# A change to a kernel

A Trainium2 kernel in raw Bass. Each change is traced through the code before it is run; then its result is given, and at the end why.

## The inputs

From the reference program:

~~~python
D_MODEL = 2048
BATCH = 1
SEQ = 256
DEPTH = 1
DEC_BATCH = 8
DEC_SEQ = 8
PAST_LEN = 256
PAGE_SIZE = 128
N_HEADS = 16
HEAD_DIM = D_MODEL // N_HEADS
KV_HEADS = 4
Q_PER_KV = N_HEADS // KV_HEADS
IDX_HEADS = 16
IDX_DIM = 64
TOPK_MAX = 256
Q_BLOCK = 64
N_BUCKETS = 32
MAX_DISTANCE = 128
HG_EXPAND = 128
HG_HEADS = D_MODEL // HG_EXPAND
HG_DK = HG_EXPAND
HG_DV = D_MODEL // HG_HEADS
HG_CHUNK = 32
MEM_LEN = 256
X_HEADS = 4
X_HEAD_DIM = D_MODEL // X_HEADS
D_FF = 11 * D_MODEL // 4
CONV_W = 3
EPS = 1e-6
A_WIDTH = N_HEADS * HEAD_DIM
KV_WIDTH = KV_HEADS * HEAD_DIM
B_WIDTH = HG_HEADS * HG_DV
HG_KWIDTH = HG_HEADS * HG_DK
MERGE_WIDTH = A_WIDTH
MIX_SIZES = (A_WIDTH, KV_WIDTH, KV_WIDTH, IDX_HEADS * IDX_DIM, IDX_HEADS, IDX_DIM,
             HG_KWIDTH, HG_KWIDTH, B_WIDTH, B_WIDTH, MERGE_WIDTH, MERGE_WIDTH)
MIX_WIDTH = sum(MIX_SIZES)
kernel_name = 'hybrid_dsa_hgrn2_memxattn_convffn_step'
~~~

The reference program's inputs, by name, type and shape:

~~~text
x_prompt: float32 [1, 256, 2048]
x_sample: float32 [8, 8, 2048]
mem_prompt: float32 [1, 256, 2048]
cache_k: float32 [1, 20, 128, 4, 128]
cache_v: float32 [1, 20, 128, 4, 128]
cache_idx_k: float32 [1, 20, 128, 64]
cache_mem_k: float32 [1, 8, 256, 4, 512]
cache_mem_v: float32 [1, 8, 256, 4, 512]
state_hgrn: float32 [1, 8, 16, 128, 128]
state_conv: float32 [1, 8, 2, 5632]
page_table: int32 [8, 2]
rel_bias: float32 [32, 16]
hg_lb: float32 [2, 2048]
g_pre_mix: float32 [1, 2048]
w_in: float32 [1, 2048, 16464]
hg_norm: float32 [1, 2048]
w_out: float32 [1, 2048, 2048]
g_post_mix: float32 [1, 2048]
g_pre_x: float32 [1, 2048]
g_mem: float32 [1, 2048]
w_xq: float32 [1, 2048, 2048]
w_xk: float32 [1, 2048, 2048]
w_xv: float32 [1, 2048, 2048]
w_xo: float32 [1, 2048, 2048]
g_post_x: float32 [1, 2048]
g_pre_ffn: float32 [1, 2048]
w_up: float32 [1, 2048, 11264]
conv_w: float32 [1, 3, 5632]
conv_b: float32 [1, 5632]
w_down: float32 [1, 5632, 2048]
g_post_ffn: float32 [1, 2048]
~~~

## The kernel

This version passes the check below. Parts that the changes do not touch are left out, as marked.

~~~python
import math
from contextlib import ExitStack
import numpy as np
import concourse.bass as bass
from concourse import mybir
FP32 = mybir.dt.float32
FP32R = mybir.dt.float32r
I32 = mybir.dt.int32
ALU = mybir.AluOpType
ACT = mybir.ActivationFunctionType
AX = mybir.AxisListType
P = 128
D = 2048
KD = D // P
SEQ = 256
DB, DT = 8, 8
NS = DB * DT
T = SEQ + NS
MEM = 256
# ... lines 20 to 23 left out
KVH, QPK, H = 4, 4, 16
IDX = 64
# ... lines 26 to 36 left out
ARENA = 53184 - R * KD * P - KD * T
# ... lines 38 to 49 left out
def parameter_rows(A):
    vec = [(0, 16 * i, A[n]) for i, n in enumerate(("g_pre_mix", "hg_norm", "g_post_mix", "g_pre_x", "g_mem",
# ... lines 52 to 57 left out
for _name, _cols in (("ident", 128), ("ones", 128), ("level", 6 * 32), ("blocks", 128), ("room", 960), ("causal", 512),
# ... lines 59 to 63 left out
def shape_constants():
# ... lines 65 to 69 left out
    put("ident", np.eye(P))
# ... lines 71 to 75 left out
    for i, l in enumerate(FINE):
# ... lines 77 to 118 left out
def hybrid_layer(nc, A, O, const_dram):
    ctx = ExitStack()
    with ctx:
        def sem(name):
            return ctx.enter_context(nc.semaphore(name))
# ... lines 124 to 129 left out
        arena = ctx.enter_context(nc.sbuf_tensor("arena", [P, ARENA], FP32))
# ... lines 131 to 136 left out
        top = [0]
        def take(*shape):
            n = int(np.prod(shape))
            a = arena[:, top[0]:top[0] + n]
# ... lines 141 to 154 left out
        def bank(i, n=1):
            return psum[:, 512 * i:512 * (i + n)]
        consts = take(NCONST)
        def const(name, rows=P):
            o, n = CONST[name]
            return consts[0:rows, o:o + n]
        ident, ones = const("ident"), const("ones")
# ... lines 162 to 176 left out
        dist_sb = arena[:, SQ_AT + 64:SQ_AT + 64 + NDIST]
        rel_sb = arena[:, SQ_AT + 64 + NDIST:SQ_AT + 64 + NDIST + H]
# ... lines 179 to 182 left out
        MIX = top[0]
        x_raw = arena[:, MIX + 1024:MIX + 1024 + KD * T].rearrange("p (k t) -> p k t", t=T)
        kT = take(KVH, T)
        vN = take(3, 512)
        sel_p = take(2, SEQ)
        sel_s = take(T)
        key_out = take(3, 512)
        ik_out = take(3, IDX)
# ... lines 191 to 196 stand in the diff
        w_ik_lo = alias("w_index_low", arena_at + 4 * C0, KD, 80)
        w_ik_hi = alias("w_index_high", arena_at + 4 * top[0], KD, 80)
        top[0] += KD * 80
        ik_dup = arena[:, C0:C0 + DB * NPG * 2 * IDX].rearrange("p (n o d) -> p n o d", n=DB * NPG, o=2)
        score = take(2, SEQ)
        relu_s = take(2, L_S)
        assert top[0] <= SPLIT_AT
        top[0] = C0 + 2 * KD * 80
# ... lines 205 to 207 left out
        ik_page = key_out.rearrange("p a b -> p (a b)")[:, 0:DB * NPG * IDX].rearrange("p (n d) -> p n d", n=DB * NPG)
        top[0] = X_AT
        ikd = take(T)
# ... lines 211 to 222 left out
        top[0] = C0
# ... lines 224 to 226 left out
        M_HI = SPLIT_AT + KD * (T - MEM)
        m_hi = alias("m_high", arena_at + 4 * M_HI, KD, MEM)
        top[0] = X_AT
# ... lines 230 to 237 left out
        top[0] = CONST["causal"][0]
        ktp = take(KVH, PAST)
# ... lines 240 to 242 left out
        top[0] = BASE
# ... lines 244 to 247 left out
        top[0] = MIX
# ... lines 249 to 274 left out
        top[0] = CONST["causal"][0]
# ... lines 276 to 280 left out
        top[0] = BASE
        qx = take(KD, T)
        top[0] = MIX + KD * T
# ... lines 284 to 287 left out
        top[0] = CONST["level"][0]
        kxT = take(3, XH, MEM)
        px = take(2, MEM)
        smx2 = take(10, 4)
        assert top[0] <= NCONST
        top[0] = MIX
# ... lines 294 to 297 left out
        kx_slot.append(arena[:, SPLIT_AT + KD * T:SPLIT_AT + KD * T + 2 * D].rearrange("p (m d) -> p m d", m=2))
        top[0] = SPLIT_AT
        pxm = take(2, 4, 2 * P)
        pp = take(2, XH, MEM)
        ppT = take(2, 2 * SEQ)
        assert top[0] <= SPLIT_AT + KD * T
        top[0] = BASE
        yT = take(FT, T)
        top[0] = BASE + 3 * D
        conv_rows = take(FF)
        assert top[0] <= BASE + FT * T
        top[0] = CONST["level"][0]
# ... lines 310 to 314 left out
        top[0] = BASE + FT * T
# ... lines 316 to 329 left out
        top[0] = BASE
        x_sample = take(D)[0:NS]
        y_part = take(4, 512)[0:NS]
        x_prompt = arena[:, X_AT:X_AT + 2 * D].rearrange("p (m d) -> p m d", m=2)
# ... lines 334 to 338 left out
        S = {n: sem(n) for n in """
            xT_saved xT_back rows_loaded0 rows_loaded1 rows_loaded2 rows_loaded3 ident_loaded xh_saved const_loaded
            par_loaded pages_loaded extra_loaded ikpage_loaded rel_loaded slab_used bank_free act_step dve_step
            small_in small_out sumsq_done setup_mm setup_evac x_T x_evac rows_act h_ready m_T m_evac x_read ik_evac
            idx_zero iw_evac idx_mm idx_free page_T page_evac dup_ready iqs_ready sidx_mm sidx_relu sidx_sum selected
            out_T out_evac out_sent memo_sent bias_stored bias_loaded bm_ready s_mm s_read s_max s_exp s_prob p_T
# ... lines 345 to 353 left out
        N = type("Semaphores", (), S)
# ... lines 355 to 362 left out
        V_ITEM = [(1, 64), (2, 64), (3, 48), (4, 32), (1, 80), (2, 80), (3, 64), (1, 96)]
# ... lines 364 to 370 left out
        B_IQ, B_K, B_V, B_QQ, B_MEM = 0, 8, 12, 16, 32
# ... lines 372 to 382 left out
        FREE = -2
        Y_CUT, Y_PARTS = 6, (1, 2, 4, 5)
        OUT_BANKS = (3, 4, 5, 6, 7, 0)
        OUT_UNITS = [(q, m) for q in range(3) for m in range(3)] + [(3, 2), (3, 0), (3, 1)]
        OUT_DVE = [u for u, (q, m) in enumerate(OUT_UNITS) if m < 2]
        OUT_ACT = [u for u, (q, m) in enumerate(OUT_UNITS) if m == 2]
        ATT_S = float(P) ** -0.5
        X_S = float(512) ** -0.5
# ... lines 391 to 402 stand in the diff
        mem_v = A["cache_mem_v"][0].rearrange("b (m p) h d -> b p m (h d)", p=P)
        hg_in = A["state_hgrn"][0].rearrange("b h c v -> h c b v")
        hg_out_s = O["new_hgrn_sample"][0].rearrange("b h c v -> h c b v")
        hg_out_p = O["new_hgrn_prompt"][0, 0]
        iq_cols = iq_s.rearrange("p b (j t) -> p b j t", t=DT)
        row_of_token = ident.rearrange("p (i h t) -> p h i t", h=4, t=DT)[:, 0:2]
        ROWS_AT, TURN_AT = [H + 2 * b + 1 for b in range(DB)], [H + 2 * b + 2 for b in range(DB)]
        def two_back(it, per, g):
# ... lines 411 to 413 left out
        def _(sp):
            for m, (_, rows) in enumerate(TOK):
                sp.dma_start(x_rows[0:rows, m, :], x_rows_of[m]).then_inc(rows_loaded[m], 16)
            for g, r0, src in parameter_rows(A)[8:]:
                sp.dma_start(par_rows[r0:r0 + src.shape[0], g, :], src).then_inc(N.par_loaded, 16)
            def slab(s, j, src):
                sp.wait_ge(N.slab_used, s - (R - 1))
                sp.dma_start(ring[:, j], src).then_inc(slab_ready[j], 16)
# ... lines 422 to 434 left out
            stretch(B_QQ, 16, w_in, O_Q)
# ... lines 436 to 442 left out
            with sp.Fori(0, NHG // 2) as it:
                for e in range(2):
                    for g, col in enumerate((O_HF, O_HQ, O_HI, O_HG, O_GA, O_GB)):
# ... lines 446 to 457 left out
            def kx_load(i, src):
                slot, _ = kx_item(i)
                sp.dma_start(kx_slot[slot], src).then_inc(kx_loaded[slot], 16)
# ... lines 461 to 473 left out
            for b in (0, 2, 1, 3, 4, 5, 6, 7):
# ... lines 475 to 480 left out
                slot, _ = V_ITEM[b]
# ... lines 482 to 500 left out
            for q in range(4):
                c = slice(q * 512, (q + 1) * 512)
                sp.wait_ge(N.xo_edve, 2 * q + 2)
                sp.dma_start(O["y_prompt"][0].rearrange("(m p) d -> p m d", p=P)[:, :, c], x_prompt[:, :, c])\
# ... lines 505 to 507 left out
        def _(pe):
            mm, tr = nc.tensor.matmul, nc.tensor.transpose
# ... lines 510 to 529 left out
            def by_chunks(s0, tiles, lo, hi_ready, lo_ready, b0=0):
# ... lines 531 to 547 left out
                if b0 == 0:
                    pe.wait_ge(N.bank_free, s0 + FREE)
# ... lines 550 to 569 left out
            def project_split(s0, tiles, lo, split, count):
# ... lines 571 to 576 left out
                with pe.Fori(1, tiles // R) as it:
                    for j in range(R):
                        pe.wait_ge(N.bank_free, it * R + s0 + j + FREE - 1)
                        three_products(j, it * R + s0 - B_SPLIT + j + 1, lo, split, count).then_inc(N.slab_used, 1)
            def rows_T(m):
                rows = TOK[m][1]
                pe.wait_ge(rows_loaded[m], 16)
                for q in range(4):
# ... lines 585 to 587 left out
                    for c in range(4):
                        f = 4 * q + c
                        last = tr(bank(2 + i % 6)[:, c * rows:(c + 1) * rows], x_rows[0:rows, m, f * P:(f + 1) * P],
                                  ident[0:rows, 0:rows])
# ... lines 592 to 597 left out
            for g, rows in enumerate(PAR_ROWS):
                last = tr(bank(0)[:, g * P:g * P + rows], par_rows[0:rows, g, :], ident[0:rows, 0:rows])
            last.then_inc(N.setup_mm, 1)
            def roots():
                pe.wait_ge(N.x_evac, 12)
                pe.wait_ge(N.small_in, 3)
                for m, (t0, rows) in enumerate(TOK):
                    last = mm(bank(7)[:, t0:t0 + rows], ones[0:rows], diag[0:rows, m, 0:rows], start=True, stop=True)
# ... lines 606 to 615 left out
            def tile(n):
                if n < R:
                    pe.wait_ge(N.x_evac, 11 + n)
                else:
                    pe.wait_ge(N.bank_free, n - 1 + FREE)
# ... lines 621 to 623 left out
            def memory_T(groups):
                pe.wait_ge(N.rows_act, KD + 2)
                for g in groups:
                    if g >= 4:
                        pe.wait_ge(N.m_evac, g - 3)
                    for c in range(2):
                        for m in range(2):
                            at, f = (2 * c + m) * P, 2 * g + c
                            last = tr(bank(3 + g % 4)[:, at:at + P], m_rows[:, m, f * P:(f + 1) * P], ident)
# ... lines 633 to 641 left out
            def index_weights():
                pe.wait_ge(N.ik_evac, 3)
                pe.wait_ge(N.setup_evac, 2)
                for m in range(2):
                    tr(bank(7)[:, m * H:(m + 1) * H], iwT[0:H, m * P:(m + 1) * P], ident[0:H, 0:H])
                mm(bank(7)[:, 64:64 + NS], const("heads_of", H), iwT[0:H, SEQ:T], start=True, stop=True)\
                    .then_inc(N.setup_mm, 1)
            def index_scores(n):
# ... lines 650 to 654 left out
                for hp in range(2):
                    rows = slice(64 * hp, 64 * hp + 64)
                    last = mm(bank(2 + 2 * (n % 2) + hp)[:, 0:kk], iqT[rows, j, qt * P:(qt + 1) * P], ikd[rows, 0:kk],
                              start=True, stop=True)
                last.then_inc(N.idx_mm, 1)
            def values_T(j):
                pe.wait_ge(N.bank_free, B_V + j + 1 + FREE)
# ... lines 662 to 665 left out
                for m, (t0, rows) in enumerate(TOK):
                    last = tr(bank(7)[0:rows, m * P:(m + 1) * P], vT[:, j, t0:t0 + rows], ident)
                last.then_inc(N.v_T, 1)
            def index_pages():
                pe.wait_ge(N.idx_free, 16)
                pe.wait_ge(N.dup_ready, 1)
                for i in range(4):
                    for q in range(4):
                        last = tr(bank(2 + i)[:, q * P:(q + 1) * P], ik_dup[:, 4 * i + q].rearrange("p a d -> p (a d)"),
                                  ident)
                    last.then_inc(N.page_T, 1)
            def sample_scores(b):
                pe.wait_ge(N.page_evac, 5)
                pe.wait_ge(N.iqs_ready, 2)
                if b >= 2:
                    pe.wait_ge(N.sidx_relu, b - 1)
                else:
                    pe.wait_ge(N.v_evac, KVH)
                mm(bank(6 + b % 2)[:, 0:L_S], iq_s[:, b], ik_all[:, b], start=True, stop=True).then_inc(N.sidx_mm, 1)
            def sample_sum(b):
# ... lines 686 to 699 stand in the diff
                    pe.wait_ge(N.rel_loaded, 16)
                    pe.wait_ge(N.const_loaded, 16)
                    mm(bank(7)[0:H, 0:NDIST], rel_sb[0:NB, :], const("dist", NB), start=True, stop=True)\
                        .then_inc(N.setup_mm, 1)
            memory_T(range(4))
            index_keys()
            memory_T(range(4, 8))
            for n in range(B_K, B_MEM):
# ... lines 708 to 710 left out
                if B_V + 1 <= n <= B_V + KVH:
                    values_T(n - B_V - 1)
# ... lines 713 to 715 left out
                if n == B_QQ + 1:
                    index_pages()
                if n == B_QQ + 2:
                    sample_scores(0)
                    sample_scores(1)
                if B_QQ + 3 <= n <= B_QQ + 8:
                    sample_sum(n - B_QQ - 3)
                    sample_scores(n - B_QQ - 1)
# ... lines 724 to 731 stand in the diff
                lo = w_lo[:, j].rearrange("p k n -> p (k n)").rearrange("p (k n) -> p k n", n=512)
                if j == 0:
                    pe.wait_ge(N.bank_free, B_MEM + n + FREE)
                if n < R:
                    pe.wait_ge(N.side_low, n + 2)
                pe.wait_ge(N.slab_hi, B_MEM - B_SPLIT + n + 1)
                for k in range(R):
                    for m in (m_hi, m_lo):
# ... lines 740 to 748 left out
            def scores(u):
                if u >= 2:
                    pe.wait_ge(N.s_read, u - 1)
                b, kv = bank(2 + u % 2), kT[:, u // QPK]
                mm(b[:, 0:P], zq[:, u, 0:P], kv[:, 0:P], start=True, stop=True)
                mm(b[:, P:3 * P], zq[:, u, P:SEQ], kv[:, 0:SEQ], start=True, stop=True).then_inc(N.s_mm, 1)
            def prob_T(u):
# ... lines 756 to 758 left out
                for i in range(3):
                    last = tr(bank(4 + u % 2)[:, i * P:(i + 1) * P], prob[:, u % 2, i * P:(i + 1) * P], ident)
                last.then_inc(N.p_T, 1)
            def weigh(u):
# ... lines 763 to 765 left out
                o, c = bank(6 + u % 2), slice(u // QPK * P, (u // QPK + 1) * P)
                mm(o[:, 0:SEQ], vN[:, 0, c], probT[:, u % 2, 0:SEQ], start=True, stop=False)
                mm(o[:, P:SEQ], vN[:, 1, c], probT[:, u % 2, SEQ:384], start=False, stop=True).then_inc(N.pv_mm, 1)
            def page_T(b):
# ... lines 770 to 773 left out
                for i in range(2):
                    for hh in range(2):
                        for pg in range(NPG):
                            h = 2 * i + hh
                            last = tr(bank(2 + i)[:, (2 * hh + pg) * P:(2 * hh + pg + 1) * P],
                                      k_page[:, b % 2, pg, h * P:(h + 1) * P], ident)
                    last.then_inc(N.kt_T, 1)
            def sample_attention(b):
# ... lines 782 to 788 left out
                for h in range(KVH):
                    q4 = q_b[:, b % 2, 4 * h:4 * h + 4, :].rearrange("p g t -> p (g t)")
                    mm(s[32 * h:32 * h + 32, 0:PAST], q4, ktp[:, h, :], start=False, stop=False, skip_group_check=True)
                    last = mm(s[32 * h:32 * h + 32, PAST:T], q4, kT[:, h, SEQ:T], start=False, stop=True,
                              skip_group_check=True)
                last.then_inc(N.s_mm, 1)
            def sample_T(b):
                pe.wait_ge(N.s_prob, H + b + 1)
                pe.wait_ge(N.p_evac, H + b)
                for i in range(2):
                    tr(bank(5)[:, i * P:(i + 1) * P], prob[:, b % 2, i * P:(i + 1) * P], ident)
                tr(bank(5)[0:NS, 2 * P:3 * P], prob[:, b % 2, PAST:T], ident).then_inc(N.p_T, 1)
            def sample_weigh(b):
# ... lines 802 to 805 left out
                for pg in range(NPG):
                    for h in range(KVH):
                        mm(bank(6)[32 * h:32 * h + 32, 0:P], probT[:, b % 2, pg * P + 32 * h:pg * P + 32 * h + 32],
                           v_page[:, b % 2, pg, h * P:(h + 1) * P], start=pg == 0, stop=False, skip_group_check=True)
                for h in range(KVH):
                    last = mm(bank(6)[32 * h:32 * h + 32, 0:P], probT[0:NS, b % 2, 2 * P + 32 * h:2 * P + 32 * h + 32],
                              vN[0:NS, 2, h * P:(h + 1) * P], start=False, stop=True, skip_group_check=True)
                last.then_inc(N.pv_mm, 1)
            def sample_turn(b):
                pe.wait_ge(N.o_rows, b + 1)
                pe.wait_ge(N.o_evac, H + b)
                tr(bank(7)[:, 0:P], o_rows, ident).then_inc(N.pv_mm, 1)
# ... lines 818 to 849 left out
            def head(it, e, last_head=False):
                k1 = it * 2 + e + 1
                def tile(g):
                    n = 6 * e + g
                    pe.wait_ge(N.bank_free, it * 12 + B_HG + n + FREE - 1)
# ... lines 855 to 871 left out
                def fine_levels(out, count, groups):
                    for i in range(count):
                        kk, qq = (lev[:, FINE[i]], levq[:, FINE[i]]) if FINE[i] < LV else (f_k, hq)
                        for x in groups:
                            g, c = 32 * (x % 4), slice(32 * x, 32 * x + 32)
# ... lines 877 to 883 left out
                pe.wait_ge(N.bank_free, it * 12 + B_HG + 6 * e + 3 + FREE)
                for m, (t0, rows) in enumerate(TOK):
                    last = tr(bank(7)[0:rows, m * P:(m + 1) * P], vf[:, t0:t0 + rows], ident)
# ... lines 887 to 889 left out
                for b in range(2):
                    for g, l, at, w in ((0, 6, 224, 64), (1, 6, 224, 64), (2, 5, 192, 32), (0, 5, 192, 32)):
                        s0 = b * P + 32 * g
                        t0 = b * P + 64 if l == 6 else s0 + 32
                        mm(bank(2 + b)[32 * g:32 * g + 32, at:at + w], lev[:, l, s0:s0 + 32], levq[:, l, t0:t0 + w],
# ... lines 895 to 898 left out
                pe.wait_ge(N.v_evac, KVH + k1)
                for m, (t0, rows) in enumerate(TOK):
                    last = tr(bank(7)[0:rows, m * P:(m + 1) * P], ke[:, t0:t0 + rows], ident)
                last.then_inc(N.ke_T, 1)
                project_one(5)
                def states():
# ... lines 905 to 908 left out
                    for i in range(2):
                        r = slice(32 * i, 32 * i + 32)
# ... lines 911 to 949 left out
            def first_tiles(s0, i, in_hi, tiles):
# ... lines 951 to 959 left out
                pe.wait_ge(N.bank_free, s0 + FREE)
# ... lines 961 to 989 left out
                for j in range(R):
                    pe.wait_ge(N.bank_free, s0 + FREE + (j + 1 if j < 2 else R + j - 1))
                    three_products(j, R + n0 + j + 1, h_lo, N.h_low, KD * (i + 1)).then_inc(N.slab_used, 1)
                last_pass = tiles // R - 1
                with pe.Fori(2, last_pass) as it:
                    for j in range(R):
                        pe.wait_ge(N.bank_free, it * R + s0 + j + FREE - 1)
                        three_products(j, it * R + n0 + j + 1, h_lo, N.h_low, KD * (i + 1)).then_inc(N.slab_used, 1)
                for j in range(R):
                    closes = i == 1 and j == R - 1
                    pe.wait_ge(N.bank_free, last_pass * R + s0 + j + FREE - 1)
# ... lines 1001 to 1005 left out
            pe.wait_ge(N.bank_free, B_XQ + KD + FREE)
            def chunk_T(c):
# ... lines 1008 to 1014 left out
                for x in range(XH):
                    for mt in range(2):
                        at = (x % 2) * MEM + mt * P
                        last = tr(bank(chunk_bank(c) + x // 2)[:, at:at + P],
                                  kx_slot[slot][:, mt, x * 512 + dt * P:x * 512 + (dt + 1) * P], ident)
                last.then_inc(N.kx_T, 1)
            def chunk_scores(c):
# ... lines 1022 to 1024 left out
                if b < DB:
                    g, e = b // 4, b % 4
                    for x in range(XH):
                        last = mm(bank(g)[32 * x:32 * x + 32, 0:MEM], qm[:, g, 4 * x + dt, 32 * e:32 * e + 32],
                                  kxT[:, c % 3, x], start=e == 0 and dt == 0, stop=e == 3 and dt == XD - 1,
                                  skip_group_check=True)
                else:
                    for qt in range(2):
                        for x in range(XH):
                            last = mm(bank(4 + 2 * qt + x // 2)[:, (x % 2) * MEM:(x % 2 + 1) * MEM],
# ... lines 1035 to 1045 left out
            for c in range(XD * DB - 2, K_CHUNKS):
# ... lines 1047 to 1049 left out
                if c == XD * DB + 1:
                    pe.wait_ge(N.sx_prob, 2)
                    for g in range(2):
                        for mt in range(2):
                            last = tr(bank(0)[:, (2 * g + mt) * P:(2 * g + mt + 1) * P], px[:, g, mt * P:(mt + 1) * P], ident)
# ... lines 1055 to 1065 left out
            def prompt_T(x):
                if x >= 2:
                    pe.wait_ge(N.px_evac, x - 1)
                for mt in range(2):
                    for qt in range(2):
                        last = tr(bank(2 + x % 2)[:, mt * 256 + qt * P:mt * 256 + (qt + 1) * P],
                                  pp[:, qt, x, mt * P:(mt + 1) * P], ident)
# ... lines 1073 to 1083 left out
            def values_T(g):
                pe.wait_ge(N.ox_evac, g + 1)
                for dt in range(XD):
                    last = tr(bank(2 + g)[:, dt * P:(dt + 1) * P], oS[:, g, dt * P:(dt + 1) * P], ident)
# ... lines 1088 to 1113 left out
            for f in range(FT):
                last = tr(bank(4 + f // 32)[:, (f % 32) * 16:(f % 32) * 16 + 16], conv_rows[0:16, f * P:(f + 1) * P],
                          ident[0:16, 0:16])
            last.then_inc(N.conv_T, 1)
            first_tiles(B_UP, 1, IN_UP, 2 * FT)
            with pe.Fori(0, KD // 2) as it:
                for e in range(2):
                    pe.wait_ge(N.bank_free, it * 2 + B_DOWN + e + FREE - 1)
# ... lines 1122 to 1134 left out
            def rows_out(u):
                q, m = OUT_UNITS[u]
                t0, rows = TOK[m]
                pe.wait_ge(N.n_t, 4 * q + 4)
                if u == 5:
                    pe.wait_ge(N.bank_free, B_DOWN + KD - 1 + FREE)
# ... lines 1141 to 1144 left out
                for c in range(4):
                    last = tr(bank(OUT_BANKS[u % 6])[0:rows, c * P:(c + 1) * P], hT[:, 4 * q + c, t0:t0 + rows], ident)
# ... lines 1147 to 1151 left out
            for b in (1, 2):
                for m, r0, r1 in ((0, 0, P), (1, 0, P), (2, 0, NS), (2, NS, P)):
                    t0 = TOK[m][0]
                    last = mm(bank(b)[r0:r1, m:m + 1], sqacc[:, t0:t0 + r1 - r0], ones[:, 0:1], start=True, stop=True)
# ... lines 1156 to 1159 left out
        def _(dve):
# ... lines 1161 to 1190 left out
            for g, rows in enumerate(PAR_ROWS):
# ... lines 1192 to 1199 left out
            for m in range(3):
                last = V.tensor_scalar(diag[:, m], ident, small[:, 24 + m:25 + m], None, ALU.mult)
# ... lines 1202 to 1214 left out
            for q in range(4):
                c = slice(4 * q, 4 * q + 4)
# ... lines 1217 to 1237 left out
            for i, src in enumerate((par[:, 1, 76:120], par[:, 2, 0:44], par[:, 2, 44:88], par[:, 1, 32:76])):
                st.did(V.tensor_copy(conv_par[:, :, i], src))
# ... lines 1240 to 1251 left out
            def memory_evac(g):
                dve.wait_ge(N.m_T, g + 1)
                for c in range(2):
                    f = 2 * g + c
                    last = V.tensor_scalar(mT[:, f], bank(3 + g % 4)[:, c * MEM:(c + 1) * MEM], G_MEM[:, f:f + 1], None, ALU.mult)
# ... lines 1257 to 1264 left out
            dve.wait_ge(N.bank_free, B_K + FREE)
            for par_, off in ((0, 0), (1, 64)):
                rows = slice(off, off + 64)
# ... lines 1268 to 1276 left out
            def index_head(n):
# ... lines 1278 to 1280 left out
                for hp in range(2):
                    dst = score[:, qt, 0:kk] if j == 0 and hp == 0 else score_t[:, (2 * n + hp) % 4, 0:kk]
                    ins = V.tensor_scalar(dst, bank(2 + 2 * (n % 2) + hp)[:, 0:kk], 0.0,
# ... lines 1284 to 1292 left out
            def top(w, rounds, rows):
                for _ in range(rounds):
# ... lines 1295 to 1325 left out
                dve.wait_ge(N.selected, 3)
            for n in range(8):
                index_head(2 * n)
                index_head(2 * n + 1)
                low(B_K + 3 + n)
            prompt_begin(0)
            low(19)
            prompt_end(0)
            low(20)
# ... lines 1335 to 1340 stand in the diff
            low(28)
            sample_end()
            for n in range(29, B_MEM):
                low(n)
            for q in range(4):
                c = slice(4 * q, 4 * q + 4)
                dve.wait_ge(N.side_high, q + 2)
                V.tensor_tensor(m_lo[:, c], mT[:, c], m_hi[:, c].bitcast(FP32), ALU.subtract).then_inc(N.side_low, 1)
                if q < 2:
                    low(B_MEM + q)
# ... lines 1351 to 1357 stand in the diff
                    V.tensor_copy(mem_out[:, 1, c], bank(1)[:, c]).then_inc(N.bank_free, 1)
            def logits(u):
                dve.wait_ge(N.s_mm, u + 1)
                dve.wait_ge(N.bm_ready, 2 * u + 2)
                if u >= 2:
                    dve.wait_ge(N.p_T, u - 1)
                V.scalar_tensor_tensor(prob[:, u % 2], bank(2 + u % 2)[:, 0:384], ATT_S, bm[:, u % 2], ALU.mult, ALU.add)\
                    .then_inc(N.s_read, 1)
                dve.wait_ge(N.s_read, u + 1)
# ... lines 1367 to 1409 left out
            def input_low(src, lo, n0, chunks=range(4)):
                for q in chunks:
                    c = slice(4 * q, 4 * q + 4)
                    dve.wait_ge(N.in_hi, n0 + q + 1)
                    V.tensor_tensor(lo[:, c], src[:, c], x_hi[:, c].bitcast(FP32), ALU.subtract).then_inc(N.in_lo, 1)
            def out_low(q):
                c = slice(4 * q, 4 * q + 4)
# ... lines 1417 to 1428 left out
            def head(it, e, last_head=False):
                k1 = it * 2 + e + 1
                s0 = it * 12 + B_HG + 6 * e + FREE
# ... lines 1432 to 1464 left out
                def pairs(rows, nb, nl, src, out):
                    am = a_m[0:rows, 0:nb * nl * 32].rearrange("p (b l t) -> p b l t", b=nb, l=nl)
                    lv = level[0:rows, 0:nl * 32].rearrange("p (o l t) -> p o l t", o=1, l=nl).broadcast_to([rows, nb, nl, 32])
                    st.then(V.tensor_tensor(am, src.rearrange("p b (l t) -> p b l t", l=nl), lv, ALU.mult))
# ... lines 1469 to 1545 left out
            def squares_split(s0, i):
                st.then(V.memset(sqacc, 0.0))
                for f in range(KD - 1):
                    if f < 2:
                        slab_low(s0 + f + 2, f + 2)
                    dve.wait_ge(N.bank_free, s0 + FREE + f + 1)
# ... lines 1552 to 1555 left out
            def slab_low_part(n, j, half):
                c = slice(8 * half, 8 * half + 8)
# ... lines 1558 to 1569 left out
            def between(i, nv, g_pre, in_hi, s0):
                inverse_root(nv, 3 * i + 2)
                dve.wait_ge(N.bank_free, s0 + FREE)
# ... lines 1573 to 1607 left out
            def sample_max(g):
                dve.wait_ge(N.sx_mm, 16 * (g + 1))
                st.then(V.tensor_reduce(smx2[:, 8, g:g + 1], bank(g)[:, 0:MEM], AX.X, ALU.max, negate=True))
# ... lines 1611 to 1639 left out
            for qt in range(2):
                dve.wait_ge(N.px_exp, 4 * qt + 4)
                st.then(V.reciprocal(smx2[:, qt, :], smx2[:, 4 + qt, :]))
                V.tensor_tensor(pp[:, qt], pp[:, qt], smx2[:, qt, :].rearrange("p (x o) -> p x o", o=1)
                                .broadcast_to([P, XH, MEM]), ALU.mult).then_inc(N.px_prob, 1)
# ... lines 1645 to 1660 left out
            def conv_gate(it, e, more, ba=0, bz=1, first=()):
# ... lines 1662 to 1673 left out
                dve.wait_ge(N.bank_free, it * 4 + B_UP + 2 * e + 1 + FREE)
# ... lines 1675 to 1696 left out
                dve.wait_ge(N.bank_free, s1 + 1 + FREE)
# ... lines 1698 to 1722 left out
            y_low(0, slice(0, DOWN_K))
# ... lines 1724 to 1731 left out
            y_low(1, slice(0, Y_CUT))
            y_low(1, slice(Y_CUT, DOWN_K))
            y_low(2, slice(0, DOWN_K))
            down_low(0, 0, 2)
            y_low(3, slice(0, DOWN_K))
            def down_tile(it, e, last, first=False):
# ... lines 1738 to 1745 left out
                dve.wait_ge(N.bank_free, it * 2 + B_DOWN + FREE + e + 1)
# ... lines 1747 to 1775 left out
        def _(act):
# ... lines 1777 to 1781 left out
            for g, r0, src in parameter_rows(A)[:8]:
                act.dma_start(par_rows[r0:r0 + src.shape[0], g, :], src).then_inc(N.par_loaded, 16)
            act.preload_act_table_set("natural_log_exp_and_others")
            act.wait_ge(N.small_in, 1)
            for m, (_, rows) in enumerate(TOK):
# ... lines 1787 to 1803 left out
            def input_chunk(q):
                c = slice(4 * q, 4 * q + 4)
# ... lines 1806 to 1813 left out
            def evacuate(n, dst):
                act.wait_ge(N.slab_used, n + 1)
                F(dst, bank(n % 2)[:, 0:T], ACT.Copy).then_inc(N.bank_free, 1)
            def tile(n, dst):
                act.wait_ge(N.slab_used, n + 1)
                slab_high((n + 2) % R, 16 * ((n + 2) // R + 1))
                evacuate(n, dst)
# ... lines 1821 to 1845 left out
            keys = bank(2)[0:IDX]
            F(iwT[0:H], bank(2)[64:64 + H, 0:T], ACT.Copy, scale=(IDX ** -0.5) * (H ** -0.5)).then_inc(N.ik_evac, 1)
            F(ikd[0:64], keys[:, 0:T], ACT.Copy).then_inc(N.ik_evac, 1)
            F(ikd[64:P], keys[:, 0:T], ACT.Copy).then_inc(N.ik_evac, 1)
            act.dma_start(xh_dram, x_hi.bitcast(FP32)).then_inc(N.xh_saved, 16)
            for n in range(B_K, B_MEM):
                if n == B_QQ + 8:
                    act.wait_ge(N.idx_mm, 16)
                    act.wait_ge(N.iqs_ready, 2)
                if B_QQ <= n < B_QQ + KVH:
                    act.wait_ge(N.v_T, n - B_QQ + 1)
                if n == B_MEM - 2:
                    evacuate(n, zq[:, n - B_QQ])
                    break
                tile(n, kT[:, n - B_K] if n < B_V else vT[:, n - B_V] if n < B_QQ else zq[:, n - B_QQ])
                if B_V + 1 <= n <= B_V + KVH:
                    j = n - B_V - 1
                    act.wait_ge(N.v_T, j + 1)
                    F(vN[:, 0:2, j * P:(j + 1) * P], bank(7)[:, 0:2 * P].rearrange("p (m c) -> p m c", m=2), ACT.Copy)
                    F(vN[0:NS, 2, j * P:(j + 1) * P], bank(7)[0:NS, 2 * P:3 * P], ACT.Copy).then_inc(N.v_evac, 1)
                if n == B_QQ + 1:
                    for i in range(4):
                        act.wait_ge(N.page_T, i + 1)
                        F(ik_all[:, 2 * i:2 * i + 2, 0:PAST], bank(2 + i).rearrange("p (b s) -> p b s", b=2), ACT.Copy)\
                            .then_inc(N.page_evac, 1)
                    act.wait_ge(N.ik_evac, 3)
                    F(ik_all[:, :, PAST:L_S], ikd[:, SEQ:T].rearrange("p (b t) -> p b t", t=DT), ACT.Copy)\
                        .then_inc(N.page_evac, 1)
                if B_QQ + 2 <= n <= B_QQ + 8:
                    for b in ((0, 1) if n == B_QQ + 2 else (n - B_QQ - 1,)):
                        act.wait_ge(N.sidx_mm, b + 1)
# ... lines 1877 to 1889 stand in the diff
                F(m_hi[:, 4 * q:4 * q + 4], mT[:, 4 * q:4 * q + 4], ACT.Copy).then_inc(N.side_high, 1)
                if q == 0:
                    slab_high(B_MEM % R, 16 * (B_MEM // R + 1))
                if q == 1:
                    evacuate(B_MEM - 1, zq[:, H - 1])
                    slab_high((B_MEM + 1) % R, 16 * ((B_MEM + 1) // R + 1))
            def high(n):
                slab_high(n % R, 16 * ((B_MEM + n) // R + 1))
            def memory_evac(n):
                act.wait_ge(N.slab_used, B_MEM + n + 1)
# ... lines 1900 to 1906 stand in the diff
                        F(mem_out[:, 0, c], bank(0)[:, c], ACT.Copy).then_inc(N.bank_free, 1)
            def send(n):
                if n % R == R - 1:
                    G = n // R
                    act.wait_ge(N.bank_free, B_MEM + n + 1 + FREE)
                    act.dma_start((new_mk if G < 4 else new_mv)[:, :, (G % 4) * 512:(G % 4 + 1) * 512], mem_out)\
                        .then_inc(N.memo_sent, 16)
            def exps(u):
# ... lines 1915 to 2025 left out
            def input_high(src, heads=0, chunks=range(4)):
                for q in chunks:
                    if heads:
                        act.wait_ge(N.head_done, heads * (q + 1))
                    F(x_hi[:, 4 * q:4 * q + 4], src[:, 4 * q:4 * q + 4], ACT.Copy).then_inc(N.in_hi, 1)
            act.wait_ge(N.o_evac, H + DB)
            act.wait_ge(N.memo_sent, 128)
            def forget(it, e, b=None):
# ... lines 2034 to 2036 left out
                act.wait_ge(N.bank_free, s0 + FREE + 1)
                st.then(F(f_e, f_e, ACT.Ln, bias=ones[:, 0:1]))
                F(f_k, f_e, ACT.Exp, scale=-1.0).then_inc(N.f_gate, 1)
            def head(it, e, last_head=False):
# ... lines 2041 to 2065 left out
                act.wait_ge(N.v_T, KVH + k1)
# ... lines 2067 to 2077 left out
                act.wait_ge(N.bank_free, s0 + FREE + 6)
# ... lines 2079 to 2144 left out
            act.wait_ge(N.bank_free, B_XQ + KD + FREE)
# ... lines 2146 to 2149 left out
            def sample_exp(g):
                act.wait_ge(N.sx_max, g + 1)
                F(px[:, g], bank(g)[:, 0:MEM], ACT.Exp, bias=smx2[:, 8, 2 + g:3 + g], scale=X_S,
# ... lines 2153 to 2160 left out
            for qt in range(2):
                act.wait_ge(N.px_max, qt + 1)
                for x in range(XH):
                    F(pp[:, qt, x], bank(4 + 2 * qt + x // 2)[:, (x % 2) * MEM:(x % 2 + 1) * MEM], ACT.Exp,
# ... lines 2165 to 2233 left out
            y_high(0, slice(0, DOWN_K))
# ... lines 2235 to 2242 left out
            y_high(1, slice(0, Y_CUT))
            y_high(1, slice(Y_CUT, DOWN_K))
            act.wait_ge(N.slab_used, B_DOWN)
            act.wait_ge(N.y_done, FT)
            y_high(2, slice(0, DOWN_K))
            down_high(0, 0, 2)
            y_high(3, slice(0, DOWN_K))
# ... lines 2250 to 2279 left out
            for i, u in enumerate(OUT_ACT):
# ... lines 2281 to 2283 left out
            act.dma_start(O["y_sample"].rearrange("b t d -> (b t) d"), x_sample).then_inc(N.final_sent, 16)
        @block.gpsimd
        def _(pool):
# ... lines 2287 to 2295 left out
            pool.wait_ge(N.idx_zero, 2)
            for i in range(DB * NPG):
                pg = pool.value_load(pages[0:1, i:i + 1], min_val=0, max_val=POOL - 1)
                pool.dma_start(ik_page[:, i, :], A["cache_idx_k"][0][ds(pg, 1)].rearrange("o s d -> (o s) d"))\
                    .then_inc(N.ikpage_loaded, 16)
            pool.wait_ge(N.setup_evac, 2)
            pool.dma_start(bias_dram, dist_sb[0:H, :].rearrange("h (o n) -> h o n", o=1).broadcast_to([H, COPIES, NDIST])).then_inc(N.bias_stored, 16)
            pool.wait_ge(N.ikpage_loaded, 16 * DB * NPG)
# ... lines 2304 to 2314 stand in the diff
                return bass.AP(tensor=bias_dram.tensor, offset=offset, ap=ap)
            at = DIST0 - (SEQ - 1) + P - 1
            for p in range(0, P, COPIES):
                rows = slice(p, p + COPIES)
                pool.dma_start(toep_rows[rows], table(at - p, [[NDIST - 1, COPIES], [COPIES * NDIST, H - 1], [1, SEQ]]))\
                    .then_inc(N.bias_loaded, 16)
                pool.dma_start(toep[H - 1][rows], table((H - 1) * COPIES * NDIST + at - p, [[NDIST - 1, COPIES], [1, SEQ]]))\
                    .then_inc(N.bias_loaded, 16)
            for h in range(H):
                rows = slice(h * DT, (h + 1) * DT)
# ... lines 2325 to 2359 left out
            def head(it, e, last_head=False):
# ... lines 2361 to 2364 left out
                pool.wait_ge(N.v_evac, KVH + k1)
# ... lines 2366 to 2422 left out
            conv_prompt = O["new_conv_prompt"][0, 0].rearrange("c (f i d) -> i c f d", i=4, d=32)
            conv_sample = O["new_conv_sample"][0].rearrange("b j (f i d) -> i (b j) f d", i=4, d=32)
            for half in range(2):
                f = slice(half * (FT // 2), (half + 1) * (FT // 2))
                pool.wait_ge(N.conv_T, half + 2)
                for i in range(4):
                    pool.dma_start(conv_prompt[i][:, f], conv_turned[half][32 * i:32 * i + 2]).then_inc(N.out_sent, 16)
                    pool.dma_start(conv_sample[i][:, f], conv_turned[half][32 * i + 2:32 * i + 18]).then_inc(N.out_sent, 16)
            pool.wait_ge(N.x_fetched, 32)
            for i in range(4):
                pool.wait_ge(N.xo_eact, i + 1)
                y = x_sample[:, i * 512:(i + 1) * 512]
                G.tensor_tensor(y, y, y_part[:, i], ALU.add).then_inc(N.xo_pool, 1)
            pool.wait_ge(N.out_sent, 96 + 16 * 16)
            pool.wait_ge(N.state_sent, 32 * NHG)
            pool.wait_ge(N.memo_sent, 128)
OUT_SHAPES = {
    "y_prompt": (1, SEQ, D), "y_sample": (DB, DT, D),
    "new_k_prompt": (1, 1, SEQ, KVH, P), "new_v_prompt": (1, 1, SEQ, KVH, P), "new_idx_k_prompt": (1, 1, SEQ, IDX),
    "new_k_sample": (1, DB, DT, KVH, P), "new_v_sample": (1, DB, DT, KVH, P), "new_idx_k_sample": (1, DB, DT, IDX),
    "new_mem_k_prompt": (1, 1, MEM, XH, 512), "new_mem_v_prompt": (1, 1, MEM, XH, 512),
    "new_hgrn_prompt": (1, 1, NHG, P, P), "new_hgrn_sample": (1, DB, NHG, P, P),
    "new_conv_prompt": (1, 1, 2, FF), "new_conv_sample": (1, DB, 2, FF),
}
def kernel(**inputs):
# ... lines 2448 to 2455 left out
    O = {n: nc.dram_tensor("out_" + n, s, FP32, kind="ExternalOutput").ap() for n, s in OUT_SHAPES.items()}
    hybrid_layer(nc, A, O, A["shape_constants"])
    r = run_bass_kernel_spmd(nc, [arrays], core_ids=[0])
    return tuple(r.results[0]["out_" + n] for n in OUT_SHAPES)
~~~

## The check

Each version is built for the chip and then run in the instruction-level simulator with its race detector on. The run must end, and the outputs must be finite and agree with the reference within bounds. A version can fail by a data race, a semaphore race, a deadlock, NaN or inf, wrong values, a read of memory that it has not written, or a refusal by the build. The simulator fills memory that was never written with NaN and refuses most reads of bytes that still belong to an earlier tile. The race detector takes semaphore waits and drains, with what follows from them, as order. Queue order serves between TensorE's matmuls and transposes, except in the row-tile case below; on another engine it does not order a compute instruction's write after an earlier compute instruction's read, whatever the distance. It also counts as data races, when nothing orders them, two engines on one PSUM bank and 32-partition quadrant, reads included; two matmuls from different row tiles of one tiling mode into one bank and quadrant; and two Pool instructions in which different Q7 cores both read or both write the same 16 partitions, the cores being counted from each operand's start partition. A wait on an engine's compute instruction covers its earlier compute instructions. Most reads of SBUF or PSUM bytes last written under another tensor's name are refused, padding included.

## Change 1, to the kernel above

~~~diff
--- before.py
+++ after.py
@@ -191,6 +191,9 @@
         m_lo = alias("m_low", arena_at + 4 * top[0], KD, MEM)
         mT = take(KD, MEM)
         mem_out = key_out[:, 0:2]
+        key_rows = key_out.rearrange("p a b -> p (a b)")[:, 0:KVH * SEQ].rearrange("p (b h d) -> p b h d", h=KVH, d=32)
+        key_rows_s = key_out.rearrange("p a b -> p (a b)")[:, KVH * SEQ:KVH * T].rearrange("p (b h d) -> p b h d", h=KVH, d=32)
+        ik_rows = arena[0:IDX, top[0] - KD * MEM - 3 * IDX - 256:top[0] - KD * MEM - 3 * IDX - 256 + T].rearrange("p (b d) -> p b d", d=32)
         C0 = top[0]
         top[0] = C0
         w_ik = take(KD, 80)
@@ -391,12 +394,12 @@
         TOK = [(0, P), (P, P), (SEQ, NS)]
         x_rows_of = [A["x_prompt"][0, 0:P], A["x_prompt"][0, P:SEQ], A["x_sample"].rearrange("b t d -> (b t) d")]
         mem_rows_of = A["mem_prompt"][0].rearrange("(m p) d -> p m d", p=P)
-        new_k = O["new_k_prompt"][0, 0].rearrange("(m p) h d -> p m (h d)", p=P)
+        new_k = O["new_k_prompt"][0, 0].rearrange("(t b) h (i d) -> i t (b h) d", t=32, d=32)
         new_v = O["new_v_prompt"][0, 0].rearrange("(m p) h d -> p m (h d)", p=P)
-        new_ik = O["new_idx_k_prompt"][0, 0].rearrange("(m p) d -> p m d", p=P)
-        new_ks = O["new_k_sample"][0].rearrange("b t h d -> (b t) (h d)")
+        new_ik = O["new_idx_k_prompt"][0, 0].rearrange("(t b) (i d) -> i t b d", t=32, d=32)
+        new_ks = O["new_k_sample"][0].rearrange("b t h d -> (b t) h d").rearrange("(t b) h (i d) -> i t (b h) d", t=32, d=32)
         new_vs = O["new_v_sample"][0].rearrange("b t h d -> (b t) (h d)")
-        new_iks = O["new_idx_k_sample"][0].rearrange("b t d -> (b t) d")
+        new_iks = O["new_idx_k_sample"][0].rearrange("b t d -> (b t) d").rearrange("(t b) (i d) -> i t b d", t=32, d=32)
         new_mk = O["new_mem_k_prompt"][0, 0].rearrange("(m p) h d -> p m (h d)", p=P)
         new_mv = O["new_mem_v_prompt"][0, 0].rearrange("(m p) h d -> p m (h d)", p=P)
         mem_k = A["cache_mem_k"][0].rearrange("b (m p) h d -> b p m (h d)", p=P)
@@ -686,14 +689,6 @@
                 pe.wait_ge(N.sidx_relu, b + 1)
                 mm(bank(2)[0:NS, 0:L_S], w_sel[:, b], relu_s[:, b % 2], start=b == 0, stop=b == DB - 1)\
                     .then_inc(N.sidx_sum, 1)
-            def keys_out():
-                for m, (t0, rows) in enumerate(TOK):
-                    for h in range(KVH):
-                        last = tr(bank(3 + m)[0:rows, h * P:(h + 1) * P], kT[:, h, t0:t0 + rows], ident)
-                    last.then_inc(N.out_T, 1)
-                for m, (t0, rows) in enumerate(TOK):
-                    last = tr(bank(6)[0:rows, m * IDX:(m + 1) * IDX], ikd[0:IDX, t0:t0 + rows], ident[0:IDX, 0:IDX])
-                last.then_inc(N.out_T, 1)
             for n in range(2, B_K):
                 tile(n)
                 if n == 6:
@@ -724,8 +719,6 @@
                 if n == B_QQ + 9:
                     sample_sum(DB - 2)
                     sample_sum(DB - 1)
-                if n == B_QQ + 10:
-                    keys_out()
             def memory_slab(n):
                 j = n % R
                 hi = w_hi[:, j % 2].rearrange("p k n -> p (k n)").rearrange("p (k n) -> p k n", n=512)
@@ -1335,6 +1328,13 @@
             prompt_begin(1)
             low(21)
             prompt_end(1)
+            dve.wait_ge(N.bank_free, B_V + FREE)
+            dve.wait_ge(N.ik_evac, 3)
+            dve.wait_ge(N.dup_ready, 1)
+            for src, rows in ((kT[:, :, 0:SEQ], key_rows), (kT[:, :, SEQ:T], key_rows_s)):
+                V.transpose(rows, src.rearrange("p h (t b) -> p b h t", t=32)).then_inc(N.out_evac, 1)
+            for c, b in ((slice(0, SEQ), slice(0, 8)), (slice(SEQ, T), slice(8, 10))):
+                V.transpose(ik_rows[:, b], ikd[0:IDX, c].rearrange("p (t b) -> p b t", t=32)).then_inc(N.out_evac, 1)
             for n in range(22, 28):
                 low(n)
             sample_begin()
@@ -1351,7 +1351,7 @@
             def memory_out(n):
                 G = n // R
                 dve.wait_ge(N.slab_used, B_MEM + n + 1)
-                dve.wait_ge(N.out_sent, 96)
+                dve.wait_ge(N.out_sent, 16 * 14)
                 if G:
                     dve.wait_ge(N.memo_sent, 16 * G)
                 for c in (slice(0, MEM), slice(MEM, 2 * MEM)):
@@ -1877,13 +1877,6 @@
                         if b >= 2:
                             act.wait_ge(N.sidx_sum, b - 1)
                         F(relu_s[:, b % 2], bank(6 + b % 2)[:, 0:L_S], ACT.Relu).then_inc(N.sidx_relu, 1)
-                if n == B_QQ + 10:
-                    for m, (_, rows) in enumerate(TOK):
-                        act.wait_ge(N.out_T, m + 1)
-                        F(key_out[0:rows, m], bank(3 + m)[0:rows], ACT.Copy).then_inc(N.out_evac, 1)
-                    act.wait_ge(N.out_T, 4)
-                    F(ik_out[:, 0:2], bank(6)[:, 0:2 * IDX].rearrange("p (m c) -> p m c", m=2), ACT.Copy).then_inc(N.out_evac, 1)
-                    F(ik_out[0:NS, 2], bank(6)[0:NS, 2 * IDX:3 * IDX], ACT.Copy).then_inc(N.out_evac, 1)
             act.wait_ge(N.x_read, 2)
             act.wait_ge(N.xh_saved, 16)
             for q in range(4):
@@ -1900,7 +1893,7 @@
                 if n % R == R - 1:
                     G = n // R
                     if G == 0:
-                        act.wait_ge(N.out_sent, 96)
+                        act.wait_ge(N.out_sent, 16 * 14)
                     else:
                         act.wait_ge(N.memo_sent, 16 * G)
                     for c in (slice(0, MEM), slice(MEM, 2 * MEM)):
@@ -2304,11 +2297,18 @@
             pool.wait_ge(N.x_read, 1)
             G.tensor_copy(ik_dup, ik_page.rearrange("p n (o d) -> p n o d", o=1).broadcast_to([P, DB * NPG, 2, IDX]))\
                 .then_inc(N.dup_ready, 1)
-            pool.wait_ge(N.out_evac, 5)
+            pool.wait_ge(N.out_evac, 4)
             pool.wait_ge(N.v_evac, KVH)
-            for dst, src in ((new_k, key_out[:, 0:2]), (new_ks, key_out[0:NS, 2]), (new_v, vN[:, 0:2]),
-                             (new_vs, vN[0:NS, 2]), (new_ik, ik_out[:, 0:2]), (new_iks, ik_out[0:NS, 2])):
+            for dst, src in ((new_v, vN[:, 0:2]), (new_vs, vN[0:NS, 2])):
                 pool.dma_start(dst, src).then_inc(N.out_sent, 16)
+            for i in range(4):
+                rows = slice(32 * i, 32 * i + 32)
+                pool.dma_start(new_k[i], key_rows[rows].rearrange("p b h d -> p (b h) d")).then_inc(N.out_sent, 16)
+                pool.dma_start(new_ks[i], key_rows_s[rows].rearrange("p b h d -> p (b h) d")).then_inc(N.out_sent, 16)
+            for i in range(2):
+                rows = slice(32 * i, 32 * i + 32)
+                pool.dma_start(new_ik[i], ik_rows[rows, 0:8]).then_inc(N.out_sent, 16)
+                pool.dma_start(new_iks[i], ik_rows[rows, 8:10]).then_inc(N.out_sent, 16)
             pool.wait_ge(N.selected, 3)
             pool.wait_ge(N.bias_stored, 16)
             def table(offset, ap):
~~~

### Trace

1. The diff, hunk by hunk.
 - Views: `key_rows`, `key_rows_s` on `key_out`; `ik_rows` at a computed arena offset, 64 partitions.
 - DRAM views `new_k`, `new_ik`, `new_ks`, `new_iks` become block-ordered.
 - PE: `keys_out` and its call go (banks 3 to 6, `out_T`).
 - DVE: four `V.transpose` after `prompt_end(1)`, with waits on `bank_free`, `ik_evac`, `dup_ready`, each incrementing `out_evac`.
 - DVE `memory_out` and the ACT memory evacuation: `out_sent` 96 becomes 224.
 - ACT: the copies into `key_out` and `ik_out` go, with their `out_T` waits.
 - Pool: `out_evac` 5 becomes 4; six output DMAs become 2 + 4·2 + 2·2.

2. Do the views overlap? `key_out` is 3·512 = 1536 words. `key_rows` takes 0 to 1023 (8·4·32) and `key_rows_s` 1024 to 1279 (2·4·32). At the view's definition, `top[0] - KD * MEM` is the end of `ik_out`, since `mT` was just taken. Subtracting 192 and 256 gives `key_out` + 1280. `ik_rows` has 320 words, 1280 to 1599: the last 256 of `key_out` and the first 64 of the now unused `ik_out`. It ends 128 words before `mT`. The three views are disjoint, all named `arena`, and no space is added.

3. Is the transpose layout right? For `kT[:, :, 0:SEQ]`, `"p h (t b) -> p b h t"` with t = 32 makes token = 8t + b. The Trainium skill page on VectorE says its transpose works on independent 32×32 blocks. Block (b, h) in quadrant i then puts feature 32i + d of token 8t + b at partition 32i + t, column d. First case i = 0, t = 0, b = 0: token 0, features 0 to 31. Middle case i = 2, t = 5, b = 3: token 43, features 64 to 95. Last case i = 3, t = 31, b = 7: token 255, features 96 to 127. The destination `"(t b) h (i d) -> i t (b h) d"` names those same elements. DRAM strides of 512 for b and 128 for h merge into one dimension of 32, since 4·128 = 512. For samples b = 2, token = 2t + b, last 63. Index keys use i in 0 and 1, on 64 partitions. Both operands are FP32 in SBUF, start at partition 0, and have three free dimensions; element type and counts of 32 agree. The layout closes.

4. Who writes the sources? ACT `tile(n, kT[:, n - B_K])` fills `kT` for n = 8 to 11. The relation `B_MEM + n + 1 + FREE` in `send` shows that tile n completes at n + 1 + FREE, so tile 11 is complete at 12 − 2 = 10. `dve.wait_ge(N.bank_free, B_V + FREE)` is 10. The two ACT copies that fill both halves of `ikd` are covered by `ik_evac` 3. The sources are complete.

5. Who still uses the destination? `ik_page` is words 0 to 1023 of `key_out`; Pool reads it in the copy that raises `dup_ready`, which the DVE awaits. Pool's copy itself follows `x_read` 1. `x_raw` also covers these words, and its exact readers stand in lines left out; `bank_free` 10 comes after the input has been normalised. The four transposes write disjoint words and read none of each other's output, so no DVE wait between them is needed.

6. Does the new DVE wait block a cycle? `bank_free` 10 needs PE tiles up to 11 and ACT's evacuations, long before `low(21)`. `dup_ready` is already awaited by PE at n = 17 in `index_pages()`. Neither producer waits for `out_evac` before raising these counts. It closes.

7. The removed blocks. PE no longer writes banks 3 to 6 there. Their previous users are covered separately: `page_evac` and `sidx_relu` for the page and sample work, `idx_free` for index scores. ACT loses `out_T` waits, which only guarded the removed copies among printed lines. `out_evac` now comes from DVE alone, 2 + 2 = 4, and Pool waits for 4. That also tells Pool that the DVE has finished reading `ikd` before the later bias loads.

8. The new DMAs. Values are covered by `v_evac` 4, key rows by `out_evac` 4. Count: 2 value DMAs, 8 key DMAs, 4 index-key DMAs, 14 in all, so 16·14 = 224. DVE and ACT wait for 224 before `mem_out`, words 0 to 1023, is overwritten. All 14 must land, so that wait cannot be met by a subset. Each `new_k[i]` DMA has 32·32 runs of 128 bytes; the last dimension is contiguous, and each SBUF operand takes its partitions from dim 0.

9. Does any other wait on `out_sent` depend on the old total of 96? At Pool's end stands `pool.wait_ge(N.out_sent, 96 + 16 * 16)`, which the diff leaves alone. The convolution loop adds 2 halves · 4 · 2 = 16 DMAs, 256. In the old version 6 DMAs gave 96, and 96 + 256 = 352 was the full total. Now the total is 224 + 256 = 480, while the wait still asks for 352.

10. Which increments can meet 352? From 224, the wait needs 128 more, worth eight of sixteen convolution DMAs. The first half issues eight and the second another eight, after `conv_T` 2 and 3. `conv_T` orders issue against the turned data, not against earlier DMA completion. The Trainium skill's DMA page says completion on an issuing engine is not FIFO and that only the full count shows the data landed. So increments from second-half DMAs may count toward 352 while first-half ones are missing.

11. Could something between order the sixteen? The adds wait for `xo_eact` and `x_fetched`, which say nothing of the convolution stores. The later waits are on `state_sent` and `memo_sent`. No printed wait completes the first eight before the second eight start, and the last eight increments have no order against the wait at 352. Values would probably still be correct if the simulator drains its DMAs, and the wait cannot hang since 480 exceeds 352. The fault lies in the semaphore itself.

12. Weighing. The transposes, source readiness, reuse of `key_out` and the 224 count hold on the printed lines. The stale 352 is present on every schedule: a wait that different DMA increments can meet, with later increments not ordered against it. The residual doubt is whether the detector reports a closing wait on which no data access depends. The forecast is a semaphore race on `out_sent`.

Verdict before the run: it fails with a semaphore race (chance of passing: 24 in 100).

### Result

The version failed with a semaphore race.

~~~text
SemaphoreRace: Pool (I-19944) waits for semaphore $145 out_sent >= 352, which can be met by Pool (I-19916) (incremented it to 240), Pool (I-19917) (incremented it to 256), Pool (I-19918) (incremented it to 272), Pool (I-19919) (incremented it to 288), Pool (I-19920) (incremented it to 304), Pool (I-19921) (incremented it to 320), Pool (I-19922) (incremented it to 336), Pool (I-19923) (incremented it to 352) and also by Pool (I-19925) (incremented it to 368), Pool (I-19926) (incremented it to 384), Pool (I-19927) (incremented it to 400), Pool (I-19928) (incremented it to 416), Pool (I-19929) (incremented it to 432), Pool (I-19930) (incremented it to 448), Pool (I-19931) (incremented it to 464), Pool (I-19932) (incremented it to 480): on hardware the wait may pass after either.
~~~

## Trying a fix

Steps 9 to 11 found it: Pool's closing wait on `out_sent` still asks for 96 + 16 * 16 = 352, while 14 + 16 DMAs now raise it to 480. I-19916 to I-19923 reach 352, I-19925 to I-19932 go past it. The wait must ask for the full total.

~~~diff
--- before.py
+++ after.py
@@ -2434,5 +2434,5 @@
                 y = x_sample[:, i * 512:(i + 1) * 512]
                 G.tensor_tensor(y, y, y_part[:, i], ALU.add).then_inc(N.xo_pool, 1)
-            pool.wait_ge(N.out_sent, 96 + 16 * 16)
+            pool.wait_ge(N.out_sent, 16 * 14 + 16 * 16)
             pool.wait_ge(N.state_sent, 32 * NHG)
             pool.wait_ge(N.memo_sent, 128)
~~~

At 480 the closing wait needs all 30 increments, 14 from the key, value and index-key DMAs and 16 from the convolution loop, so no increment is left over to meet it early. The message itself ends at 480, so the wait can be met. The other printed waits already ask for 224. The remaining risk is a fault reported only later: a wrong value in the transposed layout, or a left-out wait that still uses an old count. Chance of passing: 85 in 100.

The patched version passed the check.

The pass confirms that 480 can be reached and that the closing wait on `out_sent` now accounts for all thirty DMAs; the patched version was not run on a chip. The patch cures the fault: the added waiting is for stores that the kernel must finish anyway. Nothing of the change is given up. The printed lines show no other stale total. The transposes passed within the whole version and were not tested alone.

## Why change 1 failed

The rule is that a wait for a count may not be met by increments other than those it counts, unless the others are ordered after the wait or after the counted ones. The detector's message states its first half; the Trainium skill's DMA page gives the reason, that DMAs of one issuing engine need not complete in order. Before the change the closing wait asked for the exact total, so no increment was left over.

On a chip the stale wait could pass with 128 of the convolution stores' 256 increments still missing, which may be spread over all sixteen stores, and by the printed lines no other wait covers them. Whether the kernel's end would still let them land is not shown and was not run.

The trace in hindsight. The forecast was right, and steps 9 to 11 decided it. Step 3's three free dimensions hold for the key transposes only; the index-key operands have two. Step 5 rested on left-out lines for the readers of `x_raw`, and step 7 named earlier bank users without all their lines. The pass of the patched version, which leaves the transposes alone, settles those doubts and the block layout of step 3 for the simulator only. The failing run settles step 12's doubt: the detector does report a closing wait that no later printed access depends on.

To carry over. When a change alters how many DMAs increment a semaphore, recompute every wait on it, including the closing one far from the edit. A total that is now too small does not hang, but different DMAs' increments can meet it, unless the others are ordered after the wait or after the counted ones.
